# A change to a kernel

A Trainium2 kernel in Tile for eight cores. Each change is traced through the code before it is run; then its result is given, and at the end why.

## The inputs

From the reference program:

~~~python
D_MODEL = 1024
BATCH = 1
SEQ = 512
DEPTH = 1
HEAD_DIM = 64
RWKV_WIDTH = D_MODEL // 2
MOBA_WIDTH = D_MODEL - RWKV_WIDTH
RWKV_HEADS = RWKV_WIDTH // HEAD_DIM
MOBA_HEADS = MOBA_WIDTH // HEAD_DIM
DECAY_RANK = 32
AAA_RANK = 32
GATE_RANK = 96
GN_EPS = 64e-5
L2_EPS = 1e-12
MOBA_BLOCK = 256
MOBA_TOPK = 3
Q_CHUNK = 128
N_GROUPS = 4
EXPERTS_PER_GROUP = 8
D_EXPERT = 256
EXPERT_TOPK = 2
LN_EPS = 1e-5
DEEPNORM_ALPHA = float((2 * DEPTH) ** 0.25)
DEEPNORM_BETA = float((8 * DEPTH) ** -0.25)
NEG_INF = -1e30
RWKV_SPLITS = (RWKV_WIDTH, RWKV_WIDTH, RWKV_WIDTH, DECAY_RANK, AAA_RANK, GATE_RANK)
MOBA_SPLITS = (MOBA_WIDTH, MOBA_WIDTH, MOBA_WIDTH)
RWKV_COLS = sum(RWKV_SPLITS)
IN_COLS = RWKV_COLS + sum(MOBA_SPLITS)
kernel_name = "rwkv7_moba_hier_moe_deepnorm"
_drawn_inputs = setup_float32
def setup_float32(seed: int = 0) -> dict:
    key = jax.random.key(0)
    ks = jax.random.split(key, 32)
    f32 = jnp.float32
    D = D_MODEL
    nrm = lambda k, shape, s: jax.random.normal(k, shape, f32) * s
    return {
        "x": nrm(ks[0], (BATCH, SEQ, D), 1.0),
        "w_in": nrm(ks[1], (D, IN_COLS), D ** -0.5),
        "mu_shift": jax.random.uniform(ks[2], (RWKV_COLS,), f32),
        "w0": nrm(ks[3], (RWKV_WIDTH,), 0.5),
        "w_lora_up": nrm(ks[4], (DECAY_RANK, RWKV_WIDTH), 0.1 * DECAY_RANK ** -0.5),
        "a0": nrm(ks[5], (RWKV_WIDTH,), 0.1),
        "a_lora_up": nrm(ks[6], (AAA_RANK, RWKV_WIDTH), 0.1 * AAA_RANK ** -0.5),
        "g_lora_up": nrm(ks[7], (GATE_RANK, RWKV_WIDTH), GATE_RANK ** -0.5),
        "k_k": 0.85 + nrm(ks[8], (RWKV_WIDTH,), 0.05),
        "k_a": 1.0 + nrm(ks[9], (RWKV_WIDTH,), 0.05),
        "r_k": nrm(ks[10], (RWKV_HEADS, HEAD_DIM), 0.1),
        "gn_w": 1.0 + nrm(ks[11], (RWKV_WIDTH,), 0.01),
        "gn_b": nrm(ks[12], (RWKV_WIDTH,), 0.01),
        "w_out": nrm(ks[13], (D, D), DEEPNORM_BETA * D ** -0.5),
        "ln1_g": 1.0 + nrm(ks[14], (D,), 0.01),
        "ln1_b": nrm(ks[15], (D,), 0.01),
        "w_group": nrm(ks[16], (D, N_GROUPS), D ** -0.5),
        "b_group": nrm(ks[17], (N_GROUPS,), 0.01),
        "w_expert": nrm(ks[18], (D, N_GROUPS * EXPERTS_PER_GROUP), D ** -0.5),
        "b_expert": nrm(ks[19], (N_GROUPS * EXPERTS_PER_GROUP,), 0.01),
        "w1_exp": nrm(ks[20], (N_GROUPS, EXPERTS_PER_GROUP, D, D_EXPERT), D ** -0.5),
        "w3_exp": nrm(ks[21], (N_GROUPS, EXPERTS_PER_GROUP, D, D_EXPERT), D ** -0.5),
        "w2_exp": nrm(ks[22], (N_GROUPS, EXPERTS_PER_GROUP, D_EXPERT, D), DEEPNORM_BETA * D_EXPERT ** -0.5),
        "ln2_g": 1.0 + nrm(ks[23], (D,), 0.01),
        "ln2_b": nrm(ks[24], (D,), 0.01),
    }
def setup_float32(seed=0):
    import zlib
    import numpy as np
    out = dict(_drawn_inputs(seed))
    spreads = {}
    factors = {'w_lora_up': 8.0,
     'a0': 3.434,
     'a_lora_up': 4.569,
     'k_k': 8.0,
     'k_a': 3.345,
     'gn_w': 8.0,
     'gn_b': 8.0,
     'ln1_g': 3.723,
     'ln1_b': 3.895,
     'b_group': 8.0,
     'b_expert': 6.824,
     'ln2_g': 5.815,
     'ln2_b': 5.697}
    for name, (base, spread) in spreads.items():
        noise = np.random.default_rng([zlib.crc32(name.encode()), seed]).standard_normal(out[name].shape)
        drawn = base * np.exp(spread * noise) if base else spread * noise
        out[name] = __import__('jax').numpy.asarray(drawn.astype(out[name].dtype))
    for name, factor in factors.items():
        out[name] = (out[name] * factor).astype(out[name].dtype)
    return out
def setup_inputs():
    return {k: jnp.asarray(v).astype(jnp.bfloat16) for k, v in setup_float32(0).items()}
~~~

## The kernel

This version passes the check below.

~~~python
import contextlib
import math
import ml_dtypes
import numpy as np
import concourse.bass as bass
import concourse.tile as tile
from concourse import mybir
F32 = mybir.dt.float32
BF = mybir.dt.bfloat16
ACT = mybir.ActivationFunctionType
ALU = mybir.AluOpType
AX = mybir.AxisListType
GROUPS = [list(range(8))]
ALPHA = float(2 ** 0.25)
CDEC = 0.5 * math.exp(-0.5)
CAP = 64
def input_shard_spec():
    ax = ("core_a", "core_b", "hbm")
    return {
        "w0": (ax,), "a0": (ax,), "k_k": (ax,), "k_a": (ax,),
        "gn_w": (ax,), "gn_b": (ax,), "r_k": (ax, None),
        "w_lora_up": (None, ax), "a_lora_up": (None, ax), "g_lora_up": (None, ax),
        "w1_exp": (("core_a", "core_b"), "hbm", None, None),
        "w3_exp": (("core_a", "core_b"), "hbm", None, None),
        "w2_exp": (("core_a", "core_b"), "hbm", None, None),
    }
def _consts():
    p = np.arange(128)
    q64 = p % 64
    c64 = np.arange(64)
    e = {}
    e["id"] = np.eye(128)
    e["id2"] = q64[:, None] == c64[None]
    e["ones"] = np.ones((128, 64))
    f = {}
    f["j1"] = 0.5 * (q64[:, None] == q64[None])
    f["pa"] = ALPHA * np.eye(128)
    b = {}
    b["mle"] = q64[:, None] <= c64[None]
    b["mlt"] = q64[:, None] < c64[None]
    b["mL"] = q64[:, None] > c64[None]
    rs = np.ones((128, 4, 64))
    rs[:, :, 0] = 0
    b["rst"] = rs.reshape(128, 256)
    b["cm"] = np.where(p[None] > p[:, None], -1e30, 0.0)
    b["su"] = p[:, None] < p[None]
    b["on"] = np.ones((128, 128))
    d = np.zeros((128, 2, 32))
    for h in range(2):
        d[:, h, h * 16:(h + 1) * 16] = (p % 16)[:, None] == np.arange(16)[None]
    b["dl"] = d.reshape(128, 64)
    al, ad = ALPHA, np.zeros((128, 3, 128))
    for m in range(3):
        w = float(np.float32(al).astype(ml_dtypes.bfloat16))
        ad[:, m] = w * np.eye(128)
        al -= w
    b["ad"] = ad.reshape(128, 384)
    t = np.arange(512)
    hi, lo = (t // 16) * 16, t % 16
    ka = np.zeros((8, 4, 512))
    for h in range(8):
        sl = 2.0 ** (-(h + 1))
        ka[h] = np.stack([sl * hi, sl * lo, sl * np.ones(512), sl * np.ones(512)])
    qa = np.stack([np.ones(512), np.ones(512), -hi, -lo])
    def pack(d, dt):
        off, arrs, o = {}, [], 0
        for k, v in d.items():
            v = np.asarray(v, np.float32)
            off[k] = (o, v.shape[1])
            o += v.shape[1]
            arrs.append(v)
        return np.concatenate(arrs, 1).astype(dt), off
    fa, fo = pack(f, np.float32)
    ea, eo = pack(e, np.float32)
    ba, bo = pack(b, ml_dtypes.bfloat16)
    return fa, fo, ea, eo, ba, bo, ka.astype(ml_dtypes.bfloat16), qa.astype(ml_dtypes.bfloat16)
def kernel(tc: tile.TileContext, ins: dict, outs: list) -> None:
    nc = tc.nc
    x = ins["x"][0]
    w_in = ins["w_in"]
    out = outs[0][0]
    fa, fo, ea, eo, ba, bo, ka, qa = _consts()
    idd = nc.inline_tensor(np.eye(128).astype(ml_dtypes.bfloat16), name="id_tab")
    io = np.broadcast_to(np.arange(1, CAP + 1)[None, :, None], (128, CAP, 16)).reshape(128, CAP * 16)
    iod = nc.inline_tensor(io.astype(ml_dtypes.bfloat16), name="io_tab")
    ced = nc.inline_tensor(ea, name="ce_tab")
    cfd = nc.inline_tensor(fa, name="cf_tab")
    cbd = nc.inline_tensor(ba, name="cb_tab")
    kad = nc.inline_tensor(ka, name="ka_tab")
    qad = nc.inline_tensor(qa, name="qa_tab")
    mm = nc.tensor.matmul
    V, S, G = nc.vector, nc.scalar, nc.gpsimd
    with tc.sbuf_pool(name="sp", bufs=1) as sp, contextlib.ExitStack() as es:
        ph1 = tc.sbuf_pool(name="sb1", bufs=1)
        sb = ph1.__enter__()
        pools = [tc.psum_pool(name="psa", bufs=3), tc.psum_pool(name="psb", bufs=2), tc.psum_pool(name="pse", bufs=2), tc.psum_pool(name="psc", bufs=1)]
        pa_, pb_, pe_, pc_ = [p.__enter__() for p in pools]
        def mkps(pool, nm):
            return lambda shape=(128, 512), dt=F32: pool.tile(list(shape), dt, name=nm, tag=nm)
        ps, psf, psq, pst = mkps(pa_, "ps"), mkps(pb_, "pf"), mkps(pe_, "pq"), mkps(pc_, "pt")
        pid = nc.sync.partition_id()
        XS = sb.tile([128, 4, 1024], BF, name="XS")
        xT = sb.tile([128, 8, 576], BF, name="xT")
        xoT = sb.tile([128, 8, 65], BF, name="xoT")
        IDB = sp.tile([128, 128], BF, name="IDB")
        CB = sp.tile([128, ba.shape[1]], BF, name="CB")
        IO = sp.tile([128, CAP * 16], BF, name="IO")
        CE = sp.tile([128, ea.shape[1]], F32, name="CE")
        CF = sp.tile([128, fa.shape[1]], F32, name="CF")
        W = sb.tile([128, 8, 544], BF, name="W")
        cb = lambda k: CB[:, bo[k][0]:bo[k][0] + bo[k][1]]
        cf = lambda k: CF[:, fo[k][0]:fo[k][0] + fo[k][1]]
        ce = lambda k: CE[:, eo[k][0]:eo[k][0] + eo[k][1]]
        idb = IDB[:]
        wv = w_in.rearrange("(k p) c -> p k c", p=128)
        xv = x.rearrange("(i p) c -> p i c", p=128)
        mu = ins["mu_shift"]
        PV = sb.tile([32, 128], BF, name="PV")
        J_WA, J_R, J_K, J_V, J_W0, J_A0, J_KK, J_KA, _ = range(9)
        V.memset(PV[:], 0.0)
        wu = sb.tile([128, 512], BF, name="wu")
        V.memset(wu[:], 0.0)
        wa = sb.tile([1, 8], F32, name="wa")
        V.memset(wa[:], 0.0)
        WLb = sb.tile([64, 64], BF, name="WLb")
        PV2 = sb.tile([32, 128], BF, name="PV2")
        V.memset(PV2[:], 0.0)
        for i in range(4):
            nc.sync.dma_start(out=XS[:, i, :], in_=xv[:, i, :])
        nc.sync.dma_start(out=W[:, :, 0:64], in_=wv[:, :, 1536:1600])
        S.dma_start(out=IDB[:], in_=idd[:, :])
        S.dma_start(out=PV[6:7, 0:64], in_=ins["k_k"][:].unsqueeze(0))
        S.dma_start(out=PV[7:8, 0:64], in_=ins["k_a"][:].unsqueeze(0))
        S.activation(wa[:], wa[:], ACT.Exp)
        WL = sb.tile([128, 64], F32, name="WL")
        WG = sb.tile([96, 64], F32, name="WG")
        Ka = sb.tile([68, 512], BF, name="Ka")
        Qa = sb.tile([68, 512], BF, name="Qa")
        GNW = sb.tile([128, 64], F32, name="GNW")
        GNB = sb.tile([128, 64], F32, name="GNB")
        XO = sp.tile([128, 512], BF, name="XO")
        WO = sp.tile([128, 8, 1024], BF, name="WO")
        LNB = sp.tile([128, 4, 512], BF, name="LNB")
        LG = sp.tile([16, 128], BF, name="LG")
        GBT = sp.tile([128, 16], F32, name="GBT")
        WR = sp.tile([128, 8, 36], F32, name="WR")
        BR = sp.tile([1, 36], F32, name="BR")
        W1 = [sp.tile([128, 8, 256], BF, name=f"W1_{e}") for e in range(4)]
        W3 = [sp.tile([128, 8, 256], BF, name=f"W3_{e}") for e in range(4)]
        W2 = [sp.tile([128, 2, 1024], BF, name=f"W2_{e}") for e in range(4)]
        def small_loads():
            G.dma_start(out=PV[0:1, 0:64], in_=mu[1536:1600].unsqueeze(0))
            for r, nme in ((4, "w0"), (5, "a0")):
                G.dma_start(out=PV[r:r + 1, 0:64], in_=ins[nme][:].unsqueeze(0))
            G.dma_start(out=WLb[0:32, :], in_=ins["w_lora_up"][:, :])
            G.dma_start(out=WLb[32:64, :], in_=ins["a_lora_up"][:, :])
            G.dma_start(out=PV2[0:1, 0:64], in_=ins["r_k"][:, :])
            G.dma_start(out=PV2[1:2, 0:96], in_=mu[1600:1696].unsqueeze(0))
            G.dma_start(out=WG[:], in_=ins["g_lora_up"][:, :])
            G.dma_start(out=GNW[:], in_=ins["gn_w"][:].partition_broadcast(128))
            G.dma_start(out=GNB[:], in_=ins["gn_b"][:].partition_broadcast(128))
        def router_loads():
            G.dma_start(out=WR[:, :, 0:4], in_=ins["w_group"].rearrange("(k p) c -> p k c", p=128))
            G.dma_start(out=WR[:, :, 4:36], in_=ins["w_expert"].rearrange("(k p) c -> p k c", p=128))
            G.dma_start(out=BR[:, 0:4], in_=ins["b_group"][:].unsqueeze(0))
            G.dma_start(out=BR[:, 4:36], in_=ins["b_expert"][:].unsqueeze(0))
        nc.sync.dma_start(out=PV[1:4, 0:64], in_=mu[0:1536].rearrange("(a b) -> a b", a=3)[:, bass.ds(pid * 64, 64)])
        nc.sync.dma_start(out=W[:, :, 160:224], in_=wv[:, :, bass.ds(pid * 64 + 512, 64)])
        nc.sync.dma_start(out=W[:, :, 224:288], in_=wv[:, :, bass.ds(pid * 64, 64)])
        nc.sync.dma_start(out=W[:, :, 288:352], in_=wv[:, :, bass.ds(pid * 64 + 1024, 64)])
        nc.sync.dma_start(out=CE[:], in_=ced[:, :])
        nc.sync.dma_start(out=CB[:], in_=cbd[:, :])
        for h in range(2):
            nc.sync.dma_start(out=XO[h * 64:(h + 1) * 64, :], in_=x[bass.ds(pid * 64, 64), h * 512:(h + 1) * 512])
        for j in range(3):
            if j == 2:
                nc.sync.dma_start(out=W[:, :, 64:160], in_=wv[:, :, 1600:1696])
            nc.sync.dma_start(out=W[:, :, 352 + j * 64:416 + j * 64], in_=wv[:, :, bass.ds(pid * 64 + 1696 + 512 * j, 64)])
        for j, nme in enumerate(("ln1_g", "ln1_b")):
            nc.sync.dma_start(out=LG[j * 8:(j + 1) * 8, :], in_=ins[nme].rearrange("(k p) -> k p", p=128))
        nc.sync.dma_start(out=Qa[64:68, :], in_=qad[:, :])
        nc.sync.dma_start(out=Ka[64:68, :], in_=kad[bass.ds(pid, 1), :, :].rearrange("o r c -> (o r) c"))
        def mid_loads():
            nc.sync.dma_start(out=CF[:], in_=cfd[:, :])
            nc.sync.dma_start(out=IO[:], in_=iod[:, :])
            wov = ins["w_out"].rearrange("(b r p) n -> b p r n", b=2, p=64)
            for b in range(2):
                nc.sync.dma_start(out=WO[b * 64:(b + 1) * 64, :, :], in_=wov[b])
            for j, nme in enumerate(("ln1_g", "ln1_b", "ln2_g", "ln2_b")):
                for h in range(2):
                    nc.sync.dma_start(out=LNB[h * 64:(h + 1) * 64, j, :], in_=ins[nme][h * 512:(h + 1) * 512].partition_broadcast(64))
            for e in range(4):
                nc.sync.dma_start(out=W1[e][:], in_=ins["w1_exp"][0, e].rearrange("(k p) f -> p k f", p=128))
                nc.sync.dma_start(out=W3[e][:], in_=ins["w3_exp"][0, e].rearrange("(k p) f -> p k f", p=128))
        def late_loads():
            for e in range(4):
                nc.sync.dma_start(out=W2[e][:], in_=ins["w2_exp"][0, e].rearrange("(k p) d -> p k d", p=128))
        Yr = sp.tile([128, 8, 2, 64], BF, name="Yr")
        HG = [sp.tile([128, 8, 256], BF, name=f"HG{j}") for j in range(2)]
        GR = sp.tile([128, 4, 4], F32, name="GR")
        PR = [sp.tile([128, 4, 2, 256], BF, name=f"PR{j}") for j in range(2)]
        OG = [sp.tile([128, 8, 256], BF, name=f"OG{j}") for j in range(2)]
        GDR = sp.tile([96, 8, 64], F32, name="GDR")
        Yrf = Yr[:].rearrange("p s b c -> p s (b c)")
        PRf = [t[:].rearrange("p i h c -> p (i h c)") for t in PR]
        cc = es.enter_context(tc.collective(
            replica_groups=GROUPS, sems=9,
            shared_outs=[Yrf, HG[0][:], HG[1][:], GR[:], PRf[0], PRf[1], OG[0][:], OG[1][:], GDR[:]]))
        def send(k, dst, src, **kw):
            inc = cc.remote_dma_broadcast_einops(dst, src, remote_sem=cc.sems[k], **kw)
            cc.wait_inc(cc.sems[k], inc, acquire=[dst])
        Yh = sp.tile([128, 8, 2, 64], BF, name="Yh")
        halves = [slice(0, 64), slice(64, 128)]
        HP = [(i, a) for i in range(4) for a in range(2)]
        ENG = mybir.EngineType
        ms1 = tc.manual_schedule(engines={ENG.PE, ENG.Activation, ENG.DVE, ENG.Pool})
        ms1.__enter__()
        DP = sb.tile([128, 4, 65], F32, name="DP")
        mh = sp.tile([128, 4], F32, name="mh")
        V.memset(xT[:, :, 0:1], 0.0)
        V.memset(DP[:, :, 0:1], 1.0)
        V.memset(mh[:], -0.5)
        zb = sp.tile([128, 512], BF, name="zb")
        G.memset(zb[:], 0.0)
        G.memset(Yh[64:128, :, 1, :], 0.0)
        pw = ps()
        for _ in range(9):
            mm(pw[:], wu[:, 0:128], wu[:], start=True, stop=True)
        small_loads()
        for i in range(4):
            tp = ps((128, 5, 128), BF)
            tq = (psq, psf)[i % 2]((128, 3, 128), BF)
            for k in range(8):
                nc.tensor.transpose(tp[:, k, :] if k < 5 else tq[:, k - 5, :], XS[:, i, k * 128:(k + 1) * 128], idb)
            V.tensor_copy(xT[:, 0:5, 1 + i * 128:129 + i * 128], tp[:])
            S.copy(xT[:, 5:8, 1 + i * 128:129 + i * 128], tq[:])
        nc.sync.dma_start(out=xoT[:], in_=xT[:, :, bass.ds(pid * 64, 65)])
        mid_loads()
        def par_proj(c0):
            t = ps((128, 4, 65))
            for k in range(8):
                for a in range(2):
                    rhs = xT[:, k, a * 64:a * 64 + 512].rearrange("p (i c) -> p i c", c=128)[:, :, 0:65]
                    mm(t[a * 64:(a + 1) * 64, :, :], W[:, k, c0:c0 + 64], rhs, start=(k == 0), stop=(k == 7))
            return t
        def mix_a(p, j, name):
            t = sb.tile([128, 4, 64], F32, name=name)
            S.activation(t[:], p[:, :, 1:65], ACT.Identity, scale=col(OM, j))
            return t
        def mix_b(t, p, j):
            V.scalar_tensor_tensor(t[:], p[:, :, 0:64], col(PT, j), t[:], op0=ALU.mult, op1=ALU.add)
        col = lambda t, j, n=128: t[0:n, j:j + 1]
        PT = sb.tile([128, 32], F32, name="PT")
        OM = sb.tile([128, 32], F32, name="OM")
        PH = sb.tile([128, 32], F32, name="PH")
        OH = sb.tile([128, 32], F32, name="OH")
        V.tensor_copy(PV[0:8, 64:128], PV[0:8, 0:64])
        pt = psf((128, 32), BF)
        nc.tensor.transpose(pt[:], PV[:], idb[0:32, 0:32])
        V.tensor_copy(PT[:], pt[:])
        V.tensor_scalar(OM[:], PT[:], -1.0, 1.0, op0=ALU.mult, op1=ALU.add)
        V.tensor_scalar(PH[:], PT[:], 0.5, None, op0=ALU.mult)
        V.tensor_scalar(OH[:], PT[:], -0.5, 1.0, op0=ALU.mult, op1=ALU.add)
        for a in range(2):
            V.tensor_copy(WL[halves[a], :], WLb[:])
        pA = par_proj(0)
        pk = par_proj(160)
        LA = mix_a(pA, J_WA, "LA")
        mix_b(LA, pA, J_WA)
        LT = sb.tile([128, 4, 64], F32, name="LT")
        S.activation(LT[:], LA[:], ACT.Tanh)
        pr = par_proj(224)
        kx = mix_a(pk, J_K, "kx")
        mix_b(kx, pk, J_K)
        za = [psf((128, 4, 64)), psf((128, 4, 64))]
        for q in range(2):
            for a in range(2):
                qs = slice(a * 64 + q * 32, a * 64 + q * 32 + 32)
                mm(za[q][halves[a], :, :], WL[qs, :], (LT, LA)[q][qs, :, :], start=True, stop=True,
                   tile_position=(a * 64 + q * 32, a * 64))
        pv = par_proj(288)
        tz = sb.tile([128, 256], F32, name="tz")
        ta = sb.tile([128, 4, 64], F32, name="ta")
        S.activation(tz[:], za[0][:], ACT.Tanh, bias=col(PH, J_W0), scale=0.5)
        V.tensor_scalar(tz[:], tz[:], 1.0, None, op0=ALU.add)
        sq = sb.tile([128, 4, 64], F32, name="sq")
        S.activation(sq[:], kx[:], ACT.Square, scale=col(PT, J_KK))
        S.activation(ta[:], za[1][:], ACT.Tanh, bias=col(PH, J_A0), scale=0.5)
        Lc = sb.tile([128, 256], F32, name="Lc")
        V.tensor_tensor_scan(Lc[:], cb("rst"), tz[:], 0.0, op0=ALU.mult, op1=ALU.add)
        na = sb.tile([128, 4, 64], F32, name="na")
        kt = sb.tile([128, 4, 64], F32, name="kt")
        bb = sb.tile([128, 4, 64], F32, name="bb")
        KP = sb.tile([128, 4, 64], F32, name="KP")
        G.tensor_scalar(na[:], ta[:], -0.5, -0.5, op0=ALU.mult, op1=ALU.add)
        G.tensor_tensor(bb[:], kx[:], na[:], op=ALU.mult)
        G.tensor_scalar(kt[:], ta[:], col(PH, J_KA), col(OH, J_KA), op0=ALU.mult, op1=ALU.add)
        G.tensor_tensor(KP[:], kx[:], kt[:], op=ALU.mult)
        GA = sb.tile([128, 4, 64], F32, name="GA")
        GB = sb.tile([128, 4, 64], F32, name="GB")
        rk = sb.tile([128, 4, 64], F32, name="rk")
        bs = sb.tile([128, 4], F32, name="bs")
        PT2 = sb.tile([128, 2], F32, name="PT2")
        OM2 = sb.tile([128, 1], F32, name="OM2")
        Vm = sb.tile([128, 4, 64], BF, name="Vm")
        VV = sb.tile([128, 4, 64], F32, name="VV")
        t_ = {}
        def qk_mm(h):
            if h == 0:
                t_["c"] = psq()
            for k in (2 * h, 2 * h + 1):
                mm(t_["c"][:], W[:, k, 352:480], xT[:, k, 1:513], start=(k == 0), stop=(k == 7))
        def qk_ev():
            S.activation(Qa[0:64, :], t_["c"][0:64, :], ACT.Copy, scale=0.125)
            S.copy(Ka[0:64, :], t_["c"][64:128, :])
        def vm_mm(h):
            if h == 0:
                t_["vm"] = psq((128, 4, 64))
            for i in (h,):
                for k in range(8):
                    mm(t_["vm"][:, i, :], xT[:, k, 1 + i * 128:129 + i * 128], W[:, k, 480:544], start=(k == 0), stop=(k == 7))
        def vm_ev():
            S.copy(Vm[:], t_["vm"][:])
        GDo = sp.tile([96, 64], F32, name="GDo")
        def gd_mm():
            p = psf((96, 65))
            for k in range(8):
                mm(p[:], W[:, k, 64:160], xoT[:, k, :], start=(k == 0), stop=(k == 7))
            S.activation(GDo[:], p[:, 1:65], ACT.Identity, scale=OM2[0:96, :])
            V.scalar_tensor_tensor(GDo[:], p[:, 0:64], PT2[0:96, 1:2], GDo[:], op0=ALU.mult, op1=ALU.add)
            S.activation(GDo[:], GDo[:], ACT.Tanh, scale=0.5)
            G.tensor_scalar(GDo[:], GDo[:], 0.5, 0.5, op0=ALU.mult, op1=ALU.add)
            send(8, GDR[:], GDo[:], repeat="R p c -> S p R c")
        def par2():
            V.tensor_copy(PV2[0:1, 64:128], PV2[0:1, 0:64])
            p = psf((128, 32), BF)
            nc.tensor.transpose(p[:], PV2[:], idb[0:32, 0:32])
            V.tensor_copy(PT2[:], p[:, 0:2])
            V.tensor_scalar(OM2[:], PT2[:, 1:2], -1.0, 1.0, op0=ALU.mult, op1=ALU.add)
        def par3():
            p = psf((128, 16), BF)
            nc.tensor.transpose(p[:], LG[:], idb[0:16, 0:16])
            V.tensor_copy(GBT[:], p[:])
        def score(i):
            n = (i + 1) * 128
            sc = t_["sc", i] = psq()
            mm(sc[:, 0:n], Qa[:, i * 128:(i + 1) * 128], Ka[:, 0:n], start=True, stop=False)
            mm(sc[:, i * 128:n], idb, cb("cm"), start=False, stop=True)
        def rmax(i):
            n = (i + 1) * 128
            mx = t_["mx", i] = sb.tile([128, 1], F32, name=f"mx{i}")
            V.reduce_max(mx[:], t_["sc", i][:, 0:n], axis=AX.X)
            V.tensor_scalar(mx[:], mx[:], -1.0, None, op0=ALU.mult)
        def expo(i):
            n = (i + 1) * 128
            Pp = t_["P", i] = sb.tile([128, 512], BF, name=f"Pp{i}")
            sm = t_["sm", i] = sb.tile([128, 1], F32, name=f"sm{i}")
            S.activation(Pp[:, 0:n], t_["sc", i][:, 0:n], ACT.Exp, bias=t_["mx", i][:], accum_out=sm[:])
        def rscale(i):
            n = (i + 1) * 128
            Pp, sm = t_["P", i], t_["sm", i]
            V.reciprocal(sm[:], sm[:])
            G.tensor_scalar(Pp[:, 0:n], Pp[:, 0:n], sm[:], 0.0, op0=ALU.mult, op1=ALU.add)
        def flip(i):
            tp = t_["tp", i] = psq((128, 4, 128), BF)
            for j in range(i + 1):
                nc.tensor.transpose(tp[:, j, :], t_["P", i][:, j * 128:(j + 1) * 128], idb)
        def pcopy(i):
            Pq = t_["Pq", i] = sb.tile([128, 4, 128], BF, name=f"Pq{i}")
            S.copy(Pq[:, 0:i + 1, :], t_["tp", i][:, 0:i + 1, :])
        def pv_mm(i):
            ty = t_["ty", i] = psq((128, 2, 64))
            for j in range(i + 1):
                mm(ty[64:128, :, :], Vm[:, j, :], t_["Pq", i][:, j, :], start=(j == 0), stop=(j == i))
        def put(i):
            ty = t_["ty", i]
            S.copy(Yh[64:128, 2 * i:2 * i + 2, 0, :], ty[64:128])
        def gate_pg():
            t_["g"] = psf((128, 4, 64))
            for i in range(4):
                mm(t_["g"][:, i, :], GDR[:, 2 * i:2 * i + 2, :], WG[:], start=True, stop=True)
        def gate_pb():
            t_["b"] = psf((128, 4))
            for i, a in HP:
                hs = halves[a]
                mm(t_["b"][hs, i:i + 1], rk[hs, i, :], PT2[hs, 0:1], start=True, stop=True)
        def gate_bs():
            S.copy(bs[:], t_["b"][:])
        def gate_ga():
            V.tensor_tensor(GA[:], t_["g"][:], GNW[:].unsqueeze(1).to_broadcast([128, 4, 64]), op=ALU.mult)
        def gate_gb():
            G.tensor_tensor(GB[:], VV[:], bs[:].unsqueeze(2).to_broadcast([128, 4, 64]), op=ALU.mult)
            G.tensor_tensor(GB[:], GB[:], GNB[:].unsqueeze(1).to_broadcast([128, 4, 64]), op=ALU.add)
        def gate_gc():
            V.tensor_tensor(GB[:], GB[:], t_["g"][:], op=ALU.mult)
        rr = mix_a(pr, J_R, "rr")
        n2 = ps((128, 4))
        for i, a in HP:
            hs = halves[a]
            mm(n2[hs, i:i + 1], sq[hs, i, :], ce("ones")[hs, 0:1], start=True, stop=True)
        qk_mm(0)
        qk_mm(1)
        DI = sb.tile([128, 4, 64], F32, name="DI")
        Lv = Lc[:].rearrange("p (i c) -> p i c", c=64)
        S.activation(DP[:, :, 1:65], Lv, ACT.Exp, scale=-CDEC)
        S.activation(DI[:], Lv, ACT.Exp, scale=CDEC)
        rn = sb.tile([128, 4], F32, name="rn")
        V.tensor_scalar(rn[:], n2[:], 1e-24, None, op0=ALU.max)
        V.reciprocal(rn[:], rn[:])
        dg = sb.tile([128, 4, 64], F32, name="dg")
        id24 = ce("id2").unsqueeze(1).to_broadcast([128, 4, 64])
        V.tensor_tensor(dg[:], id24, rn[:].unsqueeze(2).to_broadcast([128, 4, 64]), op=ALU.mult)
        nb = ps((128, 4, 64))
        for a in range(2):
            hs = halves[a]
            mm(nb[hs, :, :], ce("ones")[hs, :], dg[hs, :, :], start=True, stop=True)
        RA = sb.tile([128, 4, 2, 64], F32, name="RA")
        KB = sb.tile([128, 4, 2, 64], F32, name="KB")
        V.scalar_tensor_tensor(RA[:, :, 1, :], kx[:], col(PT, J_KK), DP[:, :, 0:64], op0=ALU.mult, op1=ALU.mult)
        V.scalar_tensor_tensor(bb[:], bb[:], col(PT, J_KK), DI[:], op0=ALU.mult, op1=ALU.mult)
        V.tensor_tensor(KB[:, :, 1, :], bb[:], nb[:], op=ALU.mult)
        qk_mm(2)
        vv = mix_a(pv, J_V, "vv")
        DS = sb.tile([128, 4], F32, name="DS")
        for a in range(2):
            S.copy(DS[halves[1 - a], :], DP[halves[a], :, 64])
        MLT = cb("mlt").unsqueeze(1).to_broadcast([128, 4, 64])
        MLE = cb("mle").unsqueeze(1).to_broadcast([128, 4, 64])
        mLb = cb("mL").unsqueeze(1).to_broadcast([128, 4, 64])
        pNt = ps((128, 4, 64))
        pN = ps((128, 4, 64))
        for i, a in HP:
            mm(pNt[halves[a], i, :], KB[halves[a], i, 1, :], RA[halves[a], i, 1, :], start=True, stop=True)
        for i, a in HP:
            mm(pN[halves[a], i, :], RA[halves[a], i, 1, :], KB[halves[a], i, 1, :], start=True, stop=True)
        mix_b(rr, pr, J_R)
        P = sb.tile([128, 4, 64], BF, name="P0")
        PTt = sb.tile([128, 4, 64], BF, name="PT0")
        NT = sb.tile([128, 4, 64], F32, name="NT")
        TB = sb.tile([128, 4, 64], BF, name="TB0")
        V.tensor_tensor(PTt[:], pNt[:], MLT, op=ALU.mult)
        V.tensor_tensor(P[:], pN[:], mLb, op=ALU.mult)
        V.tensor_tensor(NT[:], pNt[:], MLT, op=ALU.mult)
        G.tensor_tensor(TB[:], NT[:], id24, op=ALU.add)
        G.tensor_tensor(rk[:], rr[:], KP[:], op=ALU.mult)
        router_loads()
        qk_mm(3)
        qk_ev()
        V.tensor_tensor(KB[:, :, 0, :], KP[:], DI[:], op=ALU.mult)
        V.tensor_tensor(RA[:, :, 0, :], rr[:], DP[:, :, 1:65], op=ALU.mult)
        NA = sb.tile([128, 4, 64], F32, name="NA")
        MRB = sb.tile([128, 4, 64], F32, name="MRB")
        MRK = sb.tile([128, 4, 64], F32, name="MRK")
        KT = sb.tile([128, 4, 2, 64], F32, name="KT")
        RH = sb.tile([128, 4, 2, 64], F32, name="RH")
        st_ = {}
        def tr_v():
            st_["v"] = psf((128, 4, 64))
            for i, a in HP:
                mm(st_["v"][halves[a], i, :], vv[halves[a], i, :], ce("id2")[halves[a], :], start=True, stop=True)
        def tr_v2():
            S.copy(VV[:], st_["v"][:])
        def tr(src, j, dst, e):
            def f():
                st_[dst] = psf((128, 4, 64))
                for i, a in HP:
                    mm(st_[dst][halves[a], i, :], src[halves[a], i, j, :], ce("id2")[halves[a], :], start=True, stop=True)
            return f
        def mat(nm, kj, rj):
            def f():
                st_[nm] = psf((128, 4, 64))
                for i, a in HP:
                    mm(st_[nm][halves[a], i, :], KB[halves[a], i, kj, :], RA[halves[a], i, rj, :], start=True, stop=True)
            return f
        def zrhs():
            st_["z"] = psf((128, 4, 64))
            for i, a in HP:
                mm(st_["z"][halves[a], i, :], NA[halves[a], i, :], VV[halves[a], i, :], start=True, stop=True)
        def ev(fn):
            return fn
        pT = pst((128, 4, 64))
        def t_init():
            for a in range(2):
                hs = halves[a]
                mm(pT[hs, :, :], ce("id2")[hs, :], NT[hs, :, :], start=True, stop=False, skip_group_check=True)
                mm(pT[hs, :, :], IDB[hs, hs], IDB[hs, hs].unsqueeze(1).to_broadcast([64, 4, 64]), start=False, stop=False, skip_group_check=True)
        def powers(lv, P, PTt):
            p1t = ps((128, 4, 64)) if lv < 5 else None
            p1 = ps((128, 4, 64))
            if lv < 5:
                for i, a in HP:
                    mm(p1t[halves[a], i, :], P[halves[a], i, :], PTt[halves[a], i, :], start=True, stop=True)
            for i, a in HP:
                mm(p1[halves[a], i, :], PTt[halves[a], i, :], P[halves[a], i, :], start=True, stop=True)
            Pn = sb.tile([128, 4, 64], BF, name=f"P{lv}")
            PTn = sb.tile([128, 4, 64], BF, name=f"PX{lv}") if lv < 5 else None
            if lv < 5:
                V.tensor_copy(PTn[:], p1t[:])
            S.copy(Pn[:], p1[:])
            return Pn, PTn
        def grow(lv, Pl, TB):
            for i, a in HP:
                mm(pT[halves[a], i, :], Pl[halves[a], i, :], TB[halves[a], i, :], start=False, stop=(lv == 5), skip_group_check=True)
            if lv < 5:
                TBn = sb.tile([128, 4, 64], BF, name=f"TB{lv}")
                S.copy(TBn[:], pT[:])
                return TBn
        P1, PT1 = powers(1, P, PTt)
        t_init()
        par2()
        par3()
        gd_mm()
        mix_b(vv, pv, J_V)
        vm_mm(0)
        P2, PT2_ = powers(2, P1, PT1)
        TB = grow(1, P1, TB)
        vm_mm(1)
        mat("na", 0, 1)()
        P3, PT3 = powers(3, P2, PT2_)
        TB = grow(2, P2, TB)
        V.tensor_tensor(NA[:], st_["na"][:], MLT, op=ALU.mult)
        tr_v()
        tr_v2()
        vm_mm(2)
        vm_mm(3)
        vm_ev()
        P4, PT4 = powers(4, P3, PT3)
        TB = grow(3, P3, TB)
        zrhs()
        tr(RA, 1, "k", 0)()
        S.copy(RH[:, :, 1, :], st_["z"][:])
        score(3)
        P5, _ = powers(5, P4, PT4)
        V.tensor_copy(RH[:, :, 0, :], st_["k"][:])
        TB = grow(4, P4, TB)
        tr(KB, 1, "kb", 0)()
        rmax(3)
        grow(5, P5, TB)
        expo(3)
        rscale(3)
        TT = sb.tile([128, 4, 64], F32, name="TT")
        S.copy(TT[:, 0:2], pT[:, 0:2])
        V.tensor_copy(TT[:, 2:4], pT[:, 2:4])
        V.tensor_copy(KT[:, :, 1, :], st_["kb"][:])
        tr(KB, 0, "kk", 0)()
        score(2)
        S.copy(KT[:, :, 0, :], st_["kk"][:])
        XX = sb.tile([128, 4, 2, 64], F32, name="XX")
        pxs = [ps((128, 2, 2, 64)), ps((128, 2, 2, 64))]
        for i, a in HP:
            mm(pxs[i // 2][halves[a], i % 2, :, :], TT[halves[a], i, :], RH[halves[a], i, :, :], start=True, stop=True)
        S.copy(XX[:, 0:2], pxs[0][:])
        V.tensor_copy(XX[:, 2:4], pxs[1][:])
        GT = sb.tile([128, 4, 64], F32, name="GT")
        QT = sb.tile([128, 4, 64], F32, name="QT")
        HH = sb.tile([128, 4, 64], F32, name="HH")
        def gh(b):
            ph_ = ps((128, 2, 64))
            pg = ps((128, 2, 64))
            for j in range(2):
                i = 2 * b + j
                for a in range(2):
                    mm(pg[halves[a], j, :], XX[halves[a], i, 0, :], KT[halves[a], i, 1, :], start=True, stop=True)
            for j in range(2):
                i = 2 * b + j
                for a in range(2):
                    hs, ho = halves[a], halves[1 - a]
                    mm(ph_[ho, j, :], KT[hs, i, 0, :], VV[hs, i, :], start=True, stop=False)
                    mm(ph_[ho, j, :], KT[hs, i, 1, :], XX[hs, i, 1, :], start=False, stop=True)
            bl = slice(2 * b, 2 * b + 2)
            V.tensor_tensor(GT[:, bl], pg[:], id24[:, bl], op=ALU.add)
            V.tensor_tensor(HH[:, bl], ph_[:], DS[:, bl].unsqueeze(2).to_broadcast([128, 2, 64]), op=ALU.mult)
        mat("rb", 1, 0)()
        gh(0)
        rmax(2)
        expo(2)
        Ss = [None, HH[halves[1], 0, :]] + [None] * 6
        def step(c):
            i, a = c // 2, c % 2
            hs, ho = halves[a], halves[1 - a]
            nx = sb.tile([128, 64], F32, name=f"S{c + 1}")
            pc = ps((128, 64))
            mm(pc[ho, :], GT[hs, i, :], Ss[c], start=True, stop=True)
            V.scalar_tensor_tensor(nx[ho, :], pc[ho, :], DS[ho, i:i + 1], HH[ho, i, :], op0=ALU.mult, op1=ALU.add)
            Ss[c + 1] = nx[ho, :]
        pys = {}
        def py_b(i):
            py = pys[i] = (pst if i == 3 else ps)((128, 64))
            for a in range(2):
                hs = halves[a]
                c = 2 * i + a
                mm(py[hs, :], MRK[hs, i, :], VV[hs, i, :], start=True, stop=False)
                mm(py[hs, :], MRB[hs, i, :], XX[hs, i, 1, :], start=False, stop=(c == 0))
                if c > 0:
                    mm(py[hs, :], QT[hs, i, :], Ss[c], start=False, stop=True)
        mvs, rss, ycs, tys = {}, {}, {}, {}
        mv2 = [sb.tile([128, 2, 2], F32, name=f"mv{k}") for k in range(2)]
        rs2 = [sb.tile([128, 2], F32, name=f"rs{k}") for k in range(2)]
        def gn_s(i):
            st = sb.tile([128, 6], F32, name=f"st{i}")
            V.bn_stats(st[:], pys[i][:])
            V.bn_aggr(mv2[i // 2][:, i % 2, :], st[:])
        def gn_r(k):
            V.tensor_scalar(rs2[k][:], mv2[k][:, :, 1], 64e-5, None, op0=ALU.add)
            G.tensor_tensor(rs2[k][:], rs2[k][:], mh[:, 0:2], op=ALU.pow)
        def gn_a(i):
            yc = ycs[i] = sb.tile([128, 64], F32, name=f"yc{i}")
            rss[i] = rs2[i // 2][:, i % 2:i % 2 + 1]
            V.scalar_tensor_tensor(yc[:], pys[i][:], mv2[i // 2][:, i % 2, 0:1], GA[:, i, :], op0=ALU.subtract, op1=ALU.mult)
        def gn_b(i):
            V.scalar_tensor_tensor(ycs[i][:], ycs[i][:], rss[i], GB[:, i, :], op0=ALU.mult, op1=ALU.add)
        def gn_t(i):
            ty = tys[i] = psf((64, 2, 64))
            nc.tensor.transpose(ty[:].rearrange("p a c -> p (a c)"), ycs[i][:], ce("id"))
        def gn_c(i):
            S.copy(Yh[0:64, 2 * i:2 * i + 2, 0, :], tys[i][:])
            V.tensor_tensor(Yh[0:64, 2 * i:2 * i + 2, 1, :], tys[i][:], Yh[0:64, 2 * i:2 * i + 2, 0, :], op=ALU.subtract)
        pw = pst()
        def hot(n):
            for _ in range(n):
                mm(pw[:], zb[:, 0:128], zb[:], start=True, stop=True)
        step(1)
        gh(1)
        rscale(2)
        step(2)
        V.tensor_tensor(MRB[:], st_["rb"][:], MLE, op=ALU.mult)
        flip(3)
        pcopy(3)
        mat("rk", 0, 0)()
        step(3)
        score(1)
        pq = psf((128, 4, 64))
        for i, a in HP:
            mm(pq[halves[a], i, :], XX[halves[a], i, 0, :], MRB[halves[a], i, :], start=True, stop=True)
        step(4)
        V.tensor_tensor(MRK[:], st_["rk"][:], MLE, op=ALU.mult)
        gate_pb()
        gate_bs()
        gate_gb()
        step(5)
        V.tensor_tensor(QT[:], pq[:], RA[:, :, 0, :], op=ALU.add)
        gate_pg()
        step(6)
        py_b(0)
        rmax(1)
        expo(1)
        rscale(1)
        py_b(1)
        gate_ga()
        gate_gc()
        gn_s(0)
        gn_s(1)
        gn_r(0)
        py_b(2)
        py_b(3)
        gn_a(0)
        gn_a(1)
        flip(2)
        pcopy(2)
        gn_s(2)
        gn_s(3)
        gn_r(1)
        score(0)
        pv_mm(3)
        put(3)
        gn_b(0)
        gn_b(1)
        gn_t(0)
        gn_t(1)
        rmax(0)
        expo(0)
        rscale(0)
        gn_a(2)
        gn_a(3)
        pv_mm(2)
        put(2)
        flip(1)
        pcopy(1)
        gn_c(0)
        gn_c(1)
        pv_mm(1)
        put(1)
        flip(0)
        pcopy(0)
        gn_b(2)
        gn_b(3)
        gn_t(2)
        gn_t(3)
        gn_c(2)
        pv_mm(0)
        put(0)
        gn_c(3)
        Yhf = Yh[:].rearrange("p s b c -> p s (b c)")
        send(0, Yrf, Yhf, rearrange="R p S c -> S p R c")
        for p in reversed(pools):
            p.__exit__(None, None, None)
        ph1.__exit__(None, None, None)
        ps = mkps(es.enter_context(tc.psum_pool(name="psd", bufs=8, reuse_waits="tile")), "pd")
        late_loads()
        sb = es.enter_context(tc.sbuf_pool(name="sb2", bufs=1, reuse_waits="tile"))
        J = range(2)
        cj = lambda j: slice(j * 256, (j + 1) * 256)
        LNBj = lambda n, j: LNB[:, n, cj(j)]
        def warm(n, pw=None):
            if pw is None:
                pw = ps()
            for _ in range(n):
                mm(pw[:], zb[:, 0:128], zb[:], start=True, stop=True)
        po = [ps((128, 256)) for _ in J]
        ad = cb("ad").rearrange("p (m c) -> p m c", m=3)
        for j in J:
            for m in range(3):
                mm(po[j][:], ad[:, m, :], XO[:, cj(j)], start=(m == 0), stop=False, skip_group_check=True)
        GW = sb.tile([128, 8, 36], F32, name="GW")
        BW = sb.tile([128, 8, 36], F32, name="BW")
        G72 = sb.tile([128, 72], F32, name="G72")
        G.tensor_tensor(GW[:], WR[:], GBT[:, 0:8].unsqueeze(2).to_broadcast([128, 8, 36]), op=ALU.mult)
        G.tensor_tensor(BW[:], WR[:], GBT[:, 8:16].unsqueeze(2).to_broadcast([128, 8, 36]), op=ALU.mult)
        V.reduce_sum(G72[:, 0:36], GW[:].rearrange("p k c -> p c k"), axis=AX.X)
        V.reduce_sum(G72[:, 36:72], BW[:].rearrange("p k c -> p c k"), axis=AX.X)
        warm(2)
        for j in J:
            for r in range(8):
                for b in range(2):
                    for h in range(2):
                        mm(po[j][h * 64:(h + 1) * 64, :], Yr[:, r, b, :], WO[:, r, h * 512 + j * 256:h * 512 + (j + 1) * 256],
                           start=False, stop=(r == 7 and b == 1), skip_group_check=True)
        pgw = ps()
        mm(pgw[0:64, 0:72], ce("ones"), G72[:], start=True, stop=False)
        mm(pgw[0:64, 36:72], ce("ones")[0:1, :], BR[:], start=False, stop=True)
        h0 = sb.tile([128, 512], F32, name="h0")
        class LN:
            def __init__(self, nm, src, n):
                self.src, self.n = src, n
                self.st = sb.tile([128, 2, 6], F32, name=nm + "st")
                self.mv = sb.tile([128, 2], F32, name=nm + "mv")
                self.m2 = sb.tile([128, 1], F32, name=nm + "m2")
                self.ms = sb.tile([128, 2], F32, name=nm + "ms")
                self.t = sb.tile([128, 512], F32, name=nm + "t")
            def stats(self, j):
                V.bn_stats(self.st[:, j, :], self.src[j][:])
            def mean(self):
                mv = self.mv
                V.bn_aggr(mv[:], self.st[:])
                V.scalar_tensor_tensor(mv[:, 1:2], mv[:, 0:1], mv[:, 0:1], mv[:, 1:2], op0=ALU.mult, op1=ALU.add)
                self.pj = ps((128, 2))
                mm(self.pj[:], cf("j1"), mv[:], start=True, stop=True)
            def rstd(self):
                V.tensor_copy(self.ms[:], self.pj[:])
                V.tensor_tensor(self.m2[:], self.ms[:, 0:1], self.ms[:, 0:1], op=ALU.mult)
                V.scalar_tensor_tensor(self.m2[:], self.ms[:, 1:2], 1e-5, self.m2[:], op0=ALU.add, op1=ALU.subtract)
                G.tensor_tensor(self.m2[:], self.m2[:], mh[:, 0:1], op=ALU.pow)
            def center(self, j):
                V.scalar_tensor_tensor(self.t[:, cj(j)], self.src[j][:], self.ms[:, 0:1], LNBj(self.n, j), op0=ALU.subtract, op1=ALU.mult)
            def out(self, dst, j):
                V.scalar_tensor_tensor(dst, self.t[:, cj(j)], self.m2[:], LNBj(self.n + 1, j), op0=ALU.mult, op1=ALU.add)
        L1 = LN("l1", po, 0)
        hT = sb.tile([128, 4, 2, 64], F32, name="hT")
        ptr = [ps((128, 2, 2, 64)) for _ in J]
        L1.stats(0)
        S.copy(h0[:, cj(0)], po[0][:])
        L1.stats(1)
        S.copy(h0[:, cj(1)], po[1][:])
        for j in J:
            for q in J:
                nc.tensor.transpose(ptr[j][:, q, :, :].rearrange("p a c -> p (a c)"), h0[:, (j * 2 + q) * 128:(j * 2 + q + 1) * 128], ce("id"))
            S.copy(hT[:, j * 2:j * 2 + 2], ptr[j][:])
        L1.mean()
        L1.rstd()
        NS = sb.tile([64, 72], F32, name="NS")
        S.activation(NS[:, 0:36], pgw[0:64, 0:36], ACT.Copy, scale=-1.0)
        S.copy(NS[:, 36:72], pgw[0:64, 36:72])
        L1.center(0)
        L1.center(1)
        plg = ps((64, 36))
        for q in range(4):
            for h in range(2):
                mm(plg[:], hT[:, q, h, :], GW[:, h * 4 + q, :], start=(q == 0 and h == 0), stop=(q == 3 and h == 1))
        pgx = [ps((128, 2, 4, 64)) for _ in range(4)]
        for k2 in range(4):
            warm(4 if k2 == 3 else 3, pgx[k2][:].rearrange("p a e s -> p (a e s)"))
        hb = [sb.tile([128, 256], BF, name=f"hb{j}") for j in J]
        def hout(j):
            L1.out(hb[j][:], j)
            send(1 + j, HG[j][:], hb[j][:], repeat="R (k q) c -> S (R q) k c", sizes={"q": 16})
        lg = sb.tile([64, 36], F32, name="lg")
        hout(0)
        V.scalar_tensor_tensor(lg[:], NS[:, 0:36], L1.ms[0:64, 0:1], plg[:], op0=ALU.mult, op1=ALU.add)
        hout(1)
        V.scalar_tensor_tensor(lg[:], lg[:], L1.m2[0:64, :], NS[:, 36:72], op0=ALU.mult, op1=ALU.add)
        t8 = lambda nme, n=1: sb.tile([64, n], F32, name=nme)
        gm, ng, gs, oh, ge, eg, m8, sl, th_, gt = t8("gm"), t8("ng"), t8("gs"), t8("oh", 4), t8("ge", 4), t8("eg", 32), t8("m8", 8), t8("sl", 32), t8("thr", 32), t8("gt", 32)
        V.reduce_max(gm[:], lg[:, 0:4], axis=AX.X)
        V.tensor_scalar(oh[:], lg[:, 0:4], gm[:], 1e30, op0=ALU.is_equal, op1=ALU.mult)
        V.scalar_tensor_tensor(eg[:].rearrange("p (g e) -> p g e", g=4), oh[:].unsqueeze(2).to_broadcast([64, 4, 8]), -1e30,
                               lg[:, 4:36].rearrange("p (g e) -> p g e", g=4), op0=ALU.add, op1=ALU.add)
        V.max(m8[:], eg[:])
        G.tensor_scalar(ng[:], gm[:], -1.0, 0.0, op0=ALU.mult, op1=ALU.add)
        S.activation(ge[:], lg[:, 0:4], ACT.Exp, bias=ng[:], accum_out=gs[:])
        hm = t8("hm")
        V.tensor_scalar(hm[:], m8[:, 1:2], m8[:, 0:1], -0.5, op0=ALU.add, op1=ALU.mult)
        S.activation(th_[:], eg[:], ACT.Tanh, bias=hm[:])
        V.reciprocal(gs[:], gs[:])
        V.tensor_scalar(sl[:], eg[:], m8[:, 1:2], gs[:], op0=ALU.is_ge, op1=ALU.mult)
        V.scalar_tensor_tensor(gt[:], th_[:], 1.0, sl[:], op0=ALU.add, op1=ALU.mult)
        send(3, GR[:], gt[:].rearrange("p (s e) -> p s e", s=8), rearrange="R (i q) S e -> S (R q) i e", sizes={"q": 16})
        hf = sb.tile([128, 512], F32, name="hf")
        for j in J:
            L1.out(hf[:, cj(j)], j)
        mk = sb.tile([128, 16], BF, name="mk")
        GRf = GR[:].rearrange("p i e -> p (i e)")
        V.tensor_scalar(mk[:], GRf, 0.0, None, op0=ALU.is_gt)
        pps = ps()
        mm(pps[:, 0:16], cb("su"), mk[:], start=True, stop=False)
        for i in range(3):
            rhs = mk[:, i * 4:i * 4 + 4].unsqueeze(1).to_broadcast([128, 3 - i, 4])
            mm(pps[:, (i + 1) * 4:16].rearrange("p (i e) -> p i e", e=4), cb("on"), rhs, start=False, stop=(i == 2))
        tp1 = sb.tile([128, 16], BF, name="tp1")
        V.scalar_tensor_tensor(tp1[:], pps[:, 0:16], 1.0, mk[:], op0=ALU.add, op1=ALU.mult)
        SE = [sb.tile([128, CAP, 4], BF, name=f"SE{i}") for i in range(4)]
        SG = [sb.tile([128, CAP, 4], BF, name=f"SG{i}") for i in range(4)]
        iov = IO[:].rearrange("p (s m) -> p s m", m=16)
        XG = sb.tile([128, 8, 4, 64], BF, name="XG")
        for i in range(4):
            V.tensor_tensor(SE[i][:], iov[:, :, i * 4:(i + 1) * 4], tp1[:, i * 4:(i + 1) * 4].unsqueeze(1).to_broadcast([128, CAP, 4]), op=ALU.is_equal)
        Gh = sb.tile([128, 16], BF, name="Gh")
        V.tensor_scalar(Gh[:], GRf, 0.25, None, op0=ALU.mult)
        for i in range(4):
            V.tensor_tensor(SG[i][:], SE[i][:], Gh[:, i * 4:(i + 1) * 4].unsqueeze(1).to_broadcast([128, CAP, 4]), op=ALU.mult)
        for i in range(4):
            rhs = SE[i][:].rearrange("p s e -> p e s")
            for k in range(8):
                h, q = k // 4, k % 4
                mm(pgx[k // 2][:, k % 2, :, :], HG[q // 2][:, h * 4 + i, (q % 2) * 128:(q % 2 + 1) * 128], rhs,
                   start=False, stop=(i == 3), skip_group_check=True)
        for k2 in range(4):
            (V.tensor_copy if k2 % 2 == 0 else S.copy)(XG[:, k2 * 2:k2 * 2 + 2, :, :], pgx[k2][:])
        SGT = sb.tile([128, 2, 4, 128], BF, name="SGT")
        psg = ps((128, 2, 4, 128), BF)
        for u in range(2):
            for i in range(4):
                for e2_ in range(2):
                    nc.tensor.transpose(psg[e2_ * 64:(e2_ + 1) * 64, u, i, :], SG[i][:, :, u * 2 + e2_], idb)
        HD = sb.tile([128, 4, 2, 64], BF, name="HD")
        YG = sb.tile([128, 2, 2, 512], BF, name="YG")
        for u in range(2):
            p1 = ps((128, 2, 2, 64))
            p3 = ps((128, 2, 2, 64))
            for (pt1, Wx) in ((p1, W1), (p3, W3)):
                for e2_ in range(2):
                    e = u * 2 + e2_
                    for f in range(2):
                        for k in range(8):
                            mm(pt1[:, e2_, f, :], Wx[e][:, k, f * 128:(f + 1) * 128], XG[:, k, e, :], start=(k == 0), stop=(k == 7))
            if u == 0:
                S.copy(SGT[:], psg[:])
            th = sb.tile([128, 2, 2, 64], F32, name=f"th{u}")
            S.activation(th[:], p1[:], ACT.Tanh, scale=0.5)
            V.scalar_tensor_tensor(th[:], th[:], 1.0, p1[:], op0=ALU.add, op1=ALU.mult)
            V.tensor_tensor(HD[:, u * 2:u * 2 + 2, :, :], th[:], p3[:], op=ALU.mult)
        for j in J:
            for u in range(2):
                p2 = ps()
                for f in range(2):
                    for e2_ in range(2):
                        e = u * 2 + e2_
                        rhs = W2[e][:, f, :].rearrange("p (h j c) -> p j h c", h=2, j=2)[:, j, :, :]
                        mm(p2[e2_ * 64:(e2_ + 1) * 64, :], HD[:, e, f, :], rhs, start=(f == 0), stop=(f == 1))
                (V.tensor_copy if u == 0 else S.copy)(YG[:, u, j, :], p2[:])
        PO = [sb.tile([128, 4, 2, 256], BF, name=f"PO{j}") for j in J]
        for j in J:
            for i in range(4):
                pc = ps()
                for u in range(2):
                    mm(pc[:], SGT[:, u, i, :], YG[:, u, j, :], start=(u == 0), stop=(u == 1))
                (V.tensor_copy if i % 2 == 0 else S.copy)(PO[j][:, i, :, :].rearrange("p h c -> p (h c)"), pc[:])
            send(4 + j, PRf[j], PO[j][:].rearrange("p i h c -> p (i h c)"), rearrange="R (S q) c -> S (R q) c")
        pf = [ps((128, 256)) for _ in J]
        for j in J:
            mm(pf[j][:], cf("pa"), hf[:, cj(j)], start=True, stop=False, skip_group_check=True)
        dl = cb("dl").rearrange("p (h m) -> p h m", h=2)
        L2 = LN("l2", pf, 2)
        for j in J:
            for i in range(4):
                for h in range(2):
                    c0 = h * 64 + (i // 2) * 32
                    mm(pf[j][c0:c0 + 32, :], dl[:, i % 2, :], PR[j][:, i, h, :],
                       start=False, stop=(i == 3), tile_position=(0, c0), skip_group_check=True)
            L2.stats(j)
        L2.mean()
        L2.rstd()
        L2.center(0)
        L2.center(1)
        ob = [sb.tile([128, 256], BF, name=f"ob{j}") for j in J]
        for j in J:
            L2.out(ob[j][:], j)
            send(6 + j, OG[j][:], ob[j][:], repeat="R p c -> S p R c")
        ov_ = out.rearrange("(r p) (h j c) -> h j p r c", r=8, h=2, j=2)
        for j in J:
            for h in range(2):
                (nc.sync, nc.scalar)[h].dma_start(out=ov_[h, j], in_=OG[j][h * 64:(h + 1) * 64, :, :])
        ms1.__exit__(None, None, None)
~~~

## The check

Each version is built for the chip and then run in the instruction-level simulator with its race detector on. The run must end, and the outputs must be finite and agree with the reference within bounds. A version can fail by a data race, a semaphore race, a deadlock, NaN or inf, wrong values, a read of memory that it has not written, or a refusal by the build. The simulator fills memory that was never written with NaN and refuses most reads of bytes that still belong to an earlier tile. Tile gives a tile its slot at its first write; tiles of one tag take their slots in the order in which the code first writes them, while other ready work may be reordered; a deadlock over slots is found when the kernel is built. The race detector takes semaphore waits and drains, with what follows from them, as order. Queue order serves between TensorE's matmuls and transposes, except in the row-tile case below; on another engine it does not order a compute instruction's write after an earlier compute instruction's read, whatever the distance. It also counts as data races, when nothing orders them, two engines on one PSUM bank and 32-partition quadrant, reads included; two matmuls from different row tiles of one tiling mode into one bank and quadrant; and two Pool instructions in which different Q7 cores both read or both write the same 16 partitions, the cores being counted from each operand's start partition. A wait on an engine's compute instruction covers its earlier compute instructions. Most reads of SBUF or PSUM bytes last written under another tensor's name are refused, padding included.

## Change 1, to the kernel above

~~~diff
--- before.py
+++ after.py
@@ -585,7 +585,7 @@
             Ss[c + 1] = nx[ho, :]
         pys = {}
         def py_b(i):
-            py = pys[i] = (pst if i == 3 else ps)((128, 64))
+            py = pys[i] = (psf if i == 3 else ps)((128, 64))
             for a in range(2):
                 hs = halves[a]
                 c = 2 * i + a
@@ -610,7 +610,7 @@
         def gn_b(i):
             V.scalar_tensor_tensor(ycs[i][:], ycs[i][:], rss[i], GB[:, i, :], op0=ALU.mult, op1=ALU.add)
         def gn_t(i):
-            ty = tys[i] = psf((64, 2, 64))
+            ty = tys[i] = ps((64, 2, 64))
             nc.tensor.transpose(ty[:].rearrange("p a c -> p (a c)"), ycs[i][:], ce("id"))
         def gn_c(i):
             S.copy(Yh[0:64, 2 * i:2 * i + 2, 0, :], tys[i][:])
@@ -632,63 +632,67 @@
         pq = psf((128, 4, 64))
         for i, a in HP:
             mm(pq[halves[a], i, :], XX[halves[a], i, 0, :], MRB[halves[a], i, :], start=True, stop=True)
+        rmax(1)
+        expo(1)
         step(4)
         V.tensor_tensor(MRK[:], st_["rk"][:], MLE, op=ALU.mult)
+        score(0)
+        hot(1)
+        step(5)
+        V.tensor_tensor(QT[:], pq[:], RA[:, :, 0, :], op=ALU.add)
+        rscale(1)
+        flip(2)
+        pcopy(2)
         gate_pb()
         gate_bs()
         gate_gb()
-        step(5)
-        V.tensor_tensor(QT[:], pq[:], RA[:, :, 0, :], op=ALU.add)
+        step(6)
+        rmax(0)
+        expo(0)
         gate_pg()
-        step(6)
         py_b(0)
-        rmax(1)
-        expo(1)
-        rscale(1)
         py_b(1)
-        gate_ga()
-        gate_gc()
+        rscale(0)
         gn_s(0)
         gn_s(1)
         gn_r(0)
+        gate_ga()
         py_b(2)
         py_b(3)
+        gn_s(2)
+        gate_gc()
         gn_a(0)
         gn_a(1)
-        flip(2)
-        pcopy(2)
-        gn_s(2)
         gn_s(3)
         gn_r(1)
-        score(0)
         pv_mm(3)
         put(3)
+        flip(1)
+        pcopy(1)
+        hot(1)
+        pv_mm(2)
+        put(2)
         gn_b(0)
         gn_b(1)
+        hot(1)
         gn_t(0)
         gn_t(1)
-        rmax(0)
-        expo(0)
-        rscale(0)
         gn_a(2)
         gn_a(3)
-        pv_mm(2)
-        put(2)
-        flip(1)
-        pcopy(1)
+        gn_b(2)
+        gn_b(3)
         gn_c(0)
         gn_c(1)
         pv_mm(1)
         put(1)
         flip(0)
         pcopy(0)
-        gn_b(2)
-        gn_b(3)
+        hot(1)
         gn_t(2)
         gn_t(3)
-        gn_c(2)
         pv_mm(0)
         put(0)
+        gn_c(2)
         gn_c(3)
         Yhf = Yh[:].rearrange("p s b c -> p s (b c)")
         send(0, Yrf, Yhf, rearrange="R p S c -> S p R c")
~~~

### Trace

1. Hunks, in order.
 - `py_b(3)` takes its tile from `psf` (tag "pf", 2 banks), not `pst` (tag "pt", 1 bank).
 - `gn_t` takes `(64, 2, 64)` from `ps` (tag "ps", 3 banks), not `psf`.
 - The tail is reordered: `rmax/expo/rscale` of 1 and 0, `score(0)`, `flip(2)`, `flip(1)`, `pv_mm(2)`, the gate calls, `gn_s(2)`, `gn_b(2..3)` and `gn_c(2)` move. Four `hot(1)` calls appear, writing `pw` (tag "pt").
 - No SBUF tile, send or `cc` semaphore is added.

2. Tag "pt". Order of first writes: `pT`, then `pw` at the first `hot(1)`. Is `pT` free by then? Its last readers are `S.copy(TT[:, 0:2], pT[:, 0:2])` and `V.tensor_copy(TT[:, 2:4], pT[:, 2:4])`, both before `XX`. No later `pst()` is written, because `py_b(3)` left the tag; `pw` may hold the bank until the pool closes. With `py_b(3)` still in `pst`, `pw` would have been live across it; the first hunk removes that.

3. `hot` operands: `zb` is bf16 [128,512], filled by `G.memset(zb[:], 0.0)`. Output is 512 fp32 = 2048 bytes, one bank, `start=True`. The Trainium skill's PSUM page says such a start clears the bits of its own bank only, so no open group elsewhere is touched. `warm` binds its own parameter `pw`, so the closure sees the `pst` tile.

4. Tag "pf", 2 slots, under the engine order of `manual_schedule`: kb, kk, rb, rk, pq, b, g, py3.
 - rb waits for kb, read by the `KT` copy: earlier.
 - rk waits for kk, copied into `KT`: earlier.
 - pq waits for rb, read by `MRB`: earlier.
 - b waits for rk, read by `MRK` after `step(4)`: before `gate_pb`.
 - g needs pq or b free: `QT` and `gate_bs` both precede `gate_pg`.
 - py3 needs a slot beside live g: pq and b are both released. `gate_gc` may come later.
 None waits on a later instruction.

5. Tag "ps", 3 slots. `step(4..6)` each release through their V instruction. py0, py1, py2 then fill three. ty0 waits for py0, last read by `gn_a(0)`; ty1 for `gn_a(1)`; both precede `gn_t(0)`. ty2 takes py2's slot after `gn_a(2)`, or ty0's after `gn_c(0)`; ty3 takes another released one. All these reads stand before `gn_t(2)`. Closed.

6. Tag "pq", 2 slots: sc3, sc2, tp3, sc1, sc0, tp2, ty3, tp1, ty2, ty1, tp0, ty0.
 - sc1 after `expo(2)` and `pcopy(3)`: free.
 - sc0 uses tp3's slot while sc1 may still live.
 - tp2 needs sc1 released by `expo(1)`, now ahead of `step(4)`: yes.
 - ty3 uses tp2's slot or sc0's after `expo(0)`: both earlier.
 - tp1, ty2: `pcopy(2)`, `expo(0)` and `put(3)` have passed.
 - ty1, tp0, ty0: released by `pcopy(1)`, `put(2)`, `put(1)`.
 No cycle.

7. Producers of moved reads. `flip(2)` needs `rscale(2)`, after `gh(1)`. `rscale(1)` follows `expo(1)`; `flip(1)` follows it. `rscale(0)` precedes `flip(0)`. `pv_mm(2)` follows `pcopy(2)`. `gate_ga` precedes `gn_a(0)`; `gate_gb` precedes `gate_gc`, which precedes `gn_b(0)`. `gn_s(2)` follows `py_b(2)`; `gn_r(1)` follows `gn_s(3)`. `gn_b(2)` follows `gn_a(2)`, which sets `rss[2]`. `py_b(3)` needs `Ss[7]` from `step(6)`: present. `gn_c(2)` follows `gn_t(2)`.

8. Does `gate_pg` wait on something queued behind it on another core? `GDR` is filled by `send(8, ...)` inside `gd_mm`, far earlier on every core. No.

9. Bank collisions. `gn_c` reads `tys[i]` on S and V, but V also reads the `Yh` bytes S writes, which orders them. Row tiles: `py` and `pc` from 64-row tiles reuse banks only after V reads. `pw` is full-array, as are the first `ad` matmuls of pool "psd", so no second row tile of that mode exists. Could `pgw`, ones with K=128, M=64, follow it? It spans all rows too.

10. Pool: `rscale`, `gate_gb`, `gn_r` all start at partition 0 over 128 partitions, so each core keeps its own 16. Their inputs come from ACT or V under Tile's waits.

11. Numbers: the arithmetic is unchanged; `ty` is [64,128] fp32 and `py3` [128,64] fp32, both fully written before being read. `Yh` is complete at `send(0, ...)`: `put(0)`, `gn_c(2)` and `gn_c(3)` precede it.

12. Nothing found. The riskiest new access is `hot` writing `pw` in the bank of `pT`; the `TT` copies together with `(psf if i == 3 else ps)` close it. Forecast: the version should pass.

Verdict before the run: it passes the check (chance of passing: 90 in 100).

### Result

The version passed the check.

## Why change 1 passed

A near version deadlocked:

~~~text
concourse.bass_interp.DeadlockException: Deadlock detected!
Tile pt_981 (needed by I-982, InstMatmult from kernel.py::592) is waiting for a slot of tag 'pt' (without tag= or offset=, a tile's tag is its name) of pool 'psc' (bufs=1); all of that tag's slots are held by pt_835.
If the tiles on a line above must be live at the same time, raise bufs= for their tag or give some of them another tag.
Core 0, ins I-983, InstMatmult from kernel.py::593 deadlocked waiting for instruction I-982, InstMatmult from kernel.py::592 to start in instruction I-983
[cut]
~~~

From that version to this one:

~~~diff
--- before.py
+++ after.py
@@ -586,5 +586,5 @@
         pys = {}
         def py_b(i):
-            py = pys[i] = (pst if i == 3 else ps)((128, 64))
+            py = pys[i] = (psf if i == 3 else ps)((128, 64))
             for a in range(2):
                 hs = halves[a]
@@ -611,5 +611,5 @@
             V.scalar_tensor_tensor(ycs[i][:], ycs[i][:], rss[i], GB[:, i, :], op0=ALU.mult, op1=ALU.add)
         def gn_t(i):
-            ty = tys[i] = psf((64, 2, 64))
+            ty = tys[i] = ps((64, 2, 64))
             nc.tensor.transpose(ty[:].rearrange("p a c -> p (a c)"), ycs[i][:], ce("id"))
         def gn_c(i):
~~~

The tag "pt" has one slot. `pT` takes it first and is last read by the two copies into `TT`; `pw` takes it at the first `hot(1)`. That tile is written again by three more `hot(1)` calls, the last after `pcopy(0)`, so its slot is not free in between. `py_b(3)` lies between the first and the second call. The near version chose `(pst if i == 3 else ps)`, so the matmul with `MRK` needed a second live "pt" tile. The message names `pt_981` waiting on `pt_835` with bufs=1; `pt_835` is `pw`: the first `hot(1)` stands before `py_b(3)` in the TensorE order, so `pw` had already taken the slot from `pT`. The deciding rule, from the task and the message, is that a tile gets its slot at its first write and must find one free.

`(psf if i == 3 else ps)` removes that demand. In "pf" (two slots), `pq` is released by the `QT` addition and the bonus tile by `gate_bs()`, so `py_b(3)` fits beside the gate tile.

The second edit does not bear on the message. With `gn_t` still in `psf`, `gn_t(1)` would want a slot while `py_b(3)`'s tile waits for `gn_a(3)` and the first transpose for `gn_c(0)`, both later in the order. But `gn_a(3)` runs on VectorE and needs nothing from `gn_t(1)` or from a TensorE instruction after it, so by the code this would be a wait and not a deadlock (not run). In "ps", `gn_a(0)` and `gn_a(1)` have already freed two of three slots.

In the kernel before the change, `hot` was defined but not called, so its `pw` took no slot.

On a chip. No chip run of this version is shown, and a pass in the simulator leaves that open.

The trace in hindsight. The forecast was right. Steps 2, 4 and 5 decided it: step 2 saw that `pw` would be live across `py_b(3)` if that stayed in `pst`, and the recounts for "pf" and "ps" hold.

Step 9 is false in "It spans all rows too": that fits only the first `pgw` matmul; the second uses `ce("ones")[0:1, :]`, K = 1, and is unchanged. Its "only after V reads" is also too narrow: the tile of `py_b(3)` may take the bank of the bonus tile, which `gate_bs()` reads on ScalarE; that read releases the bank just as well.

Step 10 is false in "Their inputs come from ACT or V": the second operation of `gate_gb` reads `GB`, written by Pool, and `GNB`, loaded by `G.dma_start`. Both `gate_gb` operations start at partition 0, so each core reads its own 16 of `GB`.

The result settles the slot questions of steps 2 and 4 to 6 for the build, and the races of steps 9 and 10 in the simulator only.

To carry over. When filler matmuls repeatedly write one tile of a one-slot tag, treat that slot as held from the first call to the last, and check that no other tile of the tag is first written in between. Then recount the tag that receives the moved tile.
